# A change to a kernel

A Trainium2 kernel in Tile for eight cores. Each change is traced through the code before it is run; then its result is given, and at the end why.

## The inputs

From the reference program:

~~~python
D_MODEL = 1024
BATCH = 1
SEQ = 256
DEPTH = 2
CHUNK = 64
WINDOW = 128
WIN_CHUNKS = WINDOW // CHUNK
WIN_KEYS = WIN_CHUNKS * CHUNK
ATTN_WIDTH = D_MODEL // 2
POOL_WIDTH = D_MODEL - ATTN_WIDTH
HEAD_DIM = 64
N_Q_HEADS = ATTN_WIDTH // HEAD_DIM
N_KV_HEADS = 2
Q_PER_KV = N_Q_HEADS // N_KV_HEADS
KV_WIDTH = N_KV_HEADS * HEAD_DIM
POOL_WINDOWS = (2, 4, 8, 16)
N_POOL_GROUPS = len(POOL_WINDOWS)
POOL_GROUP_WIDTH = POOL_WIDTH // N_POOL_GROUPS
IN_WIDTH = ATTN_WIDTH + 2 * KV_WIDTH + POOL_WIDTH
D_FF = 2816
N_EXPERTS = 8
TOP_K = 2
N_DENSE = (DEPTH + 1) // 2
N_MOE = DEPTH // 2
RMS_EPS = 1e-6
kernel_name = "hybrid_swa_sink_pool_moe_sandwich"
_drawn_inputs = setup_float32
def setup_float32(seed: int = 0) -> dict:
    key = jax.random.key(0)
    ks = jax.random.split(key, 20)
    f = jnp.float32
    def nrm(k, shape, fan_in):
        return jax.random.normal(k, shape, f) * (fan_in ** -0.5)
    def gain(k, shape):
        return 1.0 + 0.1 * jax.random.normal(k, shape, f)
    return {
        "x": jax.random.normal(ks[0], (BATCH, SEQ, D_MODEL), f),
        "pre_mix_gain": gain(ks[1], (DEPTH, D_MODEL)),
        "w_in": nrm(ks[2], (DEPTH, D_MODEL, IN_WIDTH), D_MODEL),
        "attn_sinks": jax.random.normal(ks[3], (DEPTH, N_Q_HEADS), f),
        "pool_w": nrm(ks[4], (DEPTH, N_POOL_GROUPS, POOL_GROUP_WIDTH, POOL_GROUP_WIDTH), POOL_GROUP_WIDTH),
        "pool_scale": gain(ks[5], (DEPTH, POOL_WIDTH)),
        "attn_out_gain": gain(ks[6], (DEPTH, ATTN_WIDTH)),
        "pool_out_gain": gain(ks[7], (DEPTH, POOL_WIDTH)),
        "w_out": nrm(ks[8], (DEPTH, D_MODEL, D_MODEL), D_MODEL),
        "post_mix_gain": gain(ks[9], (DEPTH, D_MODEL)),
        "pre_ffn_gain": gain(ks[10], (DEPTH, D_MODEL)),
        "post_ffn_gain": gain(ks[11], (DEPTH, D_MODEL)),
        "dense_w_gate": nrm(ks[12], (N_DENSE, D_MODEL, D_FF), D_MODEL),
        "dense_w_up": nrm(ks[13], (N_DENSE, D_MODEL, D_FF), D_MODEL),
        "dense_w_down": nrm(ks[14], (N_DENSE, D_FF, D_MODEL), D_FF),
        "moe_router": nrm(ks[15], (N_MOE, D_MODEL, N_EXPERTS), D_MODEL),
        "moe_w_gate": nrm(ks[16], (N_MOE, N_EXPERTS, D_MODEL, D_FF), D_MODEL),
        "moe_w_up": nrm(ks[17], (N_MOE, N_EXPERTS, D_MODEL, D_FF), D_MODEL),
        "moe_w_down": nrm(ks[18], (N_MOE, N_EXPERTS, D_FF, D_MODEL), D_FF),
    }
def setup_float32(seed=0):
    import zlib
    import numpy as np
    out = dict(_drawn_inputs(seed))
    spreads = {}
    factors = {}
    for name, (base, spread) in spreads.items():
        noise = np.random.default_rng([zlib.crc32(name.encode()), seed]).standard_normal(out[name].shape)
        drawn = base * np.exp(spread * noise) if base else spread * noise
        out[name] = __import__('jax').numpy.asarray(drawn.astype(out[name].dtype))
    for name, factor in factors.items():
        out[name] = (out[name] * factor).astype(out[name].dtype)
    return out
def setup_inputs():
    return {k: jnp.asarray(v).astype(jnp.bfloat16) for k, v in setup_float32(0).items()}
~~~

## The kernel

This version passes the check below.

~~~python
import ml_dtypes
import numpy as np
from concourse import bass, mybir
BF = mybir.dt.bfloat16
F16 = mybir.dt.float16
F32 = mybir.dt.float32
ACT = mybir.ActivationFunctionType
ALU = mybir.AluOpType
AX = mybir.AxisListType
C8 = ("core_a", "core_b", "hbm")
G8 = [list(range(8))]
EPS = 1e-6
CAP = 128
CAP_LOW = 96
FF = 2816
ASC = 2.0**-6
def input_shard_spec():
    return {
        "pool_w": (None, ("core_a", "core_b"), None, "hbm"),
        "pool_scale": (None, C8),
        "attn_sinks": (None, C8),
        "dense_w_gate": (None, None, C8),
        "dense_w_up": (None, None, C8),
        "dense_w_down": (None, C8, None),
        "moe_w_gate": (None, C8, None, None),
        "moe_w_up": (None, C8, None, None),
        "moe_w_down": (None, C8, None, None),
    }
def _tables():
    p = np.arange(128)
    bias = np.full((8, 128, 512), -1e30, np.float32)
    for h in range(8):
        slope = 2.0 ** -(h + 1)
        for a, off in ((0, 0), (1, 256)):
            nk = 128 if a == 0 else 256
            t = a * 128 + p[:, None]
            s = np.arange(nk)[None, :]
            n = t // 64
            ok = (s // 64 == n) | (s // 64 == n - 1)
            bias[h, :, off : off + nk] = np.where(ok, -slope * np.abs(t - s), -1e30)
    pt = np.zeros((8, 128, 384), np.float32)
    for c in range(8):
        w = (2, 4, 8, 16)[c // 2]
        t = np.arange(256)
        cnt = np.minimum(t + 1, w)
        m = ((t[None, :] - t[:, None] >= 0) & (t[None, :] - t[:, None] < w)) / cnt[None, :]
        m = m - np.eye(256)
        pt[c, :, 0:256] = m[0:128, :]
        pt[c, :, 256:384] = m[128:256, 128:256]
    c16 = np.zeros((128, 128 + 64 + 128), np.float32)
    c16[:, 0:128] = np.eye(128)
    for a in range(2):
        for i in range(16):
            c16[p % 16 == i, 128 + a * 32 + a * 16 + i] = 1.0 / ASC
    c16[:, 192:] = np.arange(128)[None, :] - 512
    cb = np.zeros((128, 512), np.float32)
    cb[:, 0:128] = (p[:, None] // 64) == (p[None, :] // 64)
    cb[:, 128:256] = (p[:, None] < p[None, :]) - 512.0 * np.eye(128)
    cb[:, 256:384] = 1.0
    cb[:, 384:] = ((p[:, None] % 32) == (p[None, :] % 32)) / 1024.0
    return (
        bias.astype(ml_dtypes.bfloat16),
        pt.astype(np.float16),
        c16.astype(np.float16),
        cb.astype(ml_dtypes.bfloat16),
        (np.arange(4)[:, None] == p[None, :] // 32).astype(ml_dtypes.bfloat16),
    )
def kernel(tc, ins, outs):
    nc = tc.nc
    out = outs[0]
    tb_bias, tb_pt, tb_16, tb_b, tb_j = [nc.inline_tensor(t, name=f"tab{i}") for i, t in enumerate(_tables())]
    pid = nc.sync.partition_id()
    with tc.sbuf_pool(name="sb", bufs=1) as sb, tc.psum_pool(name="ps", bufs=1) as ps, tc.manual_schedule():
        def bank(k, name, dt=F32, cols=512):
            return ps.tile([128, cols], dt, name=name, tag=f"b{k}")
        nc.scalar.preload_act_table_set("natural_log_exp_and_others")
        zt = sb.tile([128, 512], BF, name="zt")
        nc.vector.memset(zt[:], 0.0)
        epst = sb.tile([128, 1], F32, name="epst")
        nc.vector.memset(epst[:], EPS)
        eps4 = sb.tile([128, 4], F32, name="eps4")
        nc.vector.memset(eps4[:, 0:3], 0.0)
        nc.vector.memset(eps4[:, 3:4], EPS)
        def after(dma, ins):
            tc.add_manual_dep(
                dma.ins, ins.ins.name, mybir.DependencyInfo(mybir.DependencyClass.Sync, mybir.DependencyReason.DATA), reason="pacing"
            )
        x0 = sb.tile([128, 2, 1024], BF, name="x0", tag="big", bufs=2)
        xsrc = ins["x"][0].rearrange("(a p) d -> p a d", p=128)
        nc.sync.dma_start(out=x0[:, 0], in_=xsrc[:, 0])
        nc.scalar.dma_start(out=x0[:, 1], in_=xsrc[:, 1])
        c16 = sb.tile([128, 320], F16, name="c16")
        nc.scalar.dma_start(out=c16[:], in_=tb_16[:, :])
        ident = c16[:, 0:128]
        iota = c16[:, 192:320]
        gr = sb.tile([24, 128], BF, name="gr")
        gpy = sb.tile([128, 24], F32, name="gpy")
        nc.scalar.dma_start(out=gr[0:8], in_=ins["pre_mix_gain"][0].rearrange("(k p) -> k p", p=128))
        nc.gpsimd.dma_start(out=gr[8:24, 0:64], in_=ins["attn_out_gain"].rearrange("l (r p) -> (l r) p", p=64))
        nc.gpsimd.dma_start(out=gr[8:24, 64:128], in_=ins["pool_out_gain"].rearrange("l (r p) -> (l r) p", p=64))
        def load_win(l):
            w = sb.tile([128, 8, 320], BF, name=f"win{l}", tag="win", bufs=2)
            src = ins["w_in"][l].rearrange("(k p) f -> p k f", p=128)
            nc.sync.dma_start(out=w[:, :, 0:64], in_=src[:, :, bass.ds(pid * 64, 64)])
            nc.sync.dma_start(out=w[:, :, 64:128], in_=src[:, :, bass.ds((pid // 4) * 64 + 512, 64)])
            nc.sync.dma_start(out=w[:, :, 128:192], in_=src[:, :, bass.ds((pid // 4) * 64 + 640, 64)])
            win.append(w)
            return lambda: nc.sync.dma_start(out=w[:, :, 192:320], in_=src[:, :, bass.ds((pid // 2) * 128 + 768, 128)])
        def load_wout(l):
            w = sb.tile([128, 8, 1024], BF, name=f"wout{l}", tag="wout")
            wout.append(w)
            src = ins["w_out"][l].rearrange("(b r p) f -> b p r f", b=2, p=64)
            def part(q0, q1):
                return [
                    nc.sync.dma_start(out=w[b * 64 : (b + 1) * 64, q * 2 : q * 2 + 2], in_=src[b, :, q * 2 : q * 2 + 2])
                    for q in range(8)
                    for b in range(2)
                    if q0 <= q * 2 + b < q1
                ][0]
            return part
        win, wout, wout_rest = [], [], []
        load_win(0)()
        bias = sb.tile([128, 2, 256], BF, name="bias")
        nc.sync.dma_start(out=bias[:].rearrange("p a k -> p (a k)"), in_=tb_bias[bass.ds(pid, 1)].rearrange("o p f -> p (o f)"))
        pt = sb.tile([128, 384], F16, name="pt")
        nc.sync.dma_start(out=pt[:], in_=tb_pt[bass.ds(pid, 1)].rearrange("o p f -> p (o f)"))
        xo_b = sb.tile([128, 256], BF, name="xo_b")
        nc.sync.dma_start(out=xo_b[:], in_=ins["x"][0, bass.ds(pid * 32, 32)].rearrange("t (j c) -> j t c", j=4))
        c32 = sb.tile([128, 128], F32, name="c32")
        cb = sb.tile([128, 512], BF, name="cb")
        poolw = sb.tile([128, 2, 64], BF, name="poolw")
        psc = sb.tile([128, 2], F32, name="psc")
        snk = sb.tile([128, 2], F32, name="snk")
        wr = sb.tile([128, 8, 8], BF, name="wr")
        gL = {}
        with nc.allow_non_contiguous_dma(reason="small"):
            nc.gpsimd.dma_start(out=snk[:], in_=ins["attn_sinks"].rearrange("l o -> o l").broadcast_to([128, 2]))
            nc.gpsimd.dma_start(out=psc[64:128], in_=ins["pool_scale"].rearrange("l p -> p l"))
            nc.sync.dma_start(out=poolw[:], in_=ins["pool_w"].rearrange("l o p f -> p l (o f)"))
            nc.sync.dma_start(out=cb[:], in_=tb_b[:, :])
        indj = sb.tile([4, 128], BF, name="indj")
        nc.gpsimd.dma_start(out=indj[:], in_=tb_j[:, :])
        g4t = sb.tile([4, 4, 2, 256], BF, name="g4t", tag="mact")
        g4 = {}
        for i, key in enumerate(("post_mix_gain", "pre_ffn_gain", "post_ffn_gain", "pre_mix_gain")):
            g4[key] = g4t[:, i]
            nc.gpsimd.dma_start(out=g4[key], in_=ins[key].rearrange("l (j c) -> j l c", j=4))
        nc.gpsimd.tensor_copy(c32[:], cb[:, 384:512])
        def spread_gains(copy, k, *keys):
            pg = bank(k, f"pgain{keys[0][0]}{keys[0][1]}")
            g = sb.tile([128, len(keys), 256], BF, name=f"g_{keys[0][0]}{keys[0][1]}")
            for i, (key, l) in enumerate(keys):
                nc.tensor.matmul(pg[:, i * 256 : (i + 1) * 256], lhsT=indj[:], rhs=g4[key][:, l, :], start=True, stop=True)
                gL[key, l] = g[:, i, :]
            copy(g[:].rearrange("p i c -> p (i c)"), pg[:, 0 : len(keys) * 256])
        def late_loads():
            with nc.allow_non_contiguous_dma(reason="small"):
                nc.gpsimd.dma_start(out=wr[:], in_=ins["moe_router"][0].rearrange("(k p) e -> p k e", p=128))
        wout0_part = load_wout(0)
        wout0_part(0, 7)
        dg = sb.tile([128, 8, 352], BF, name="dg", tag="dgu", bufs=2)
        du = sb.tile([128, 8, 352], BF, name="du", tag="dgu", bufs=2)
        dd = sb.tile([128, 3, 1024], BF, name="dd", tag="dd")
        def load_dense(ins_after):
            after(wout0_part(7, 8), ins_after)
            nc.sync.dma_start(out=dg[:], in_=ins["dense_w_gate"][0].rearrange("(k p) f -> p k f", p=128))
            nc.sync.dma_start(out=du[:], in_=ins["dense_w_up"][0].rearrange("(k p) f -> p k f", p=128))
            nc.sync.dma_start(out=dd[:, 0:2], in_=ins["dense_w_down"][0, 0:256].rearrange("(k p) f -> p k f", p=128))
        CH = [(0, 6), (6, 12), (12, 17), (17, 22)]
        wg = sb.tile([128, 8, FF], BF, name="wg")
        wu = sb.tile([128, 8, FF], BF, name="wu")
        WD = [(0, 3, "wdp", 1), (3, 2, "dgu", 2), (5, 2, "dgu", 2), (7, 3, "dd", 1), (10, 2, "win", 2), (12, 2, "win", 2), (14, 8, "wout", 1)]
        wd, wtiles = {}, {}
        def moe_pieces():
            sg = ins["moe_w_gate"][0, 0].rearrange("(k p) f -> p k f", p=128)
            su = ins["moe_w_up"][0, 0].rearrange("(k p) f -> p k f", p=128)
            sd = ins["moe_w_down"][0, 0].rearrange("(k p) f -> p k f", p=128)
            for b, e in CH:
                f = slice(b * 128, e * 128)
                for w, src in ((wg, sg), (wu, su)):
                    for k in range(8):
                        yield nc.sync.dma_start(out=w[:, k, f], in_=src[:, k, f])
            for b, n, tag, nb in WD:
                w = sb.tile([128, n, 1024], BF, name=f"wd{b}", tag=tag, bufs=nb)
                wtiles[b] = w
                for i in range(n):
                    wd[b + i] = w[:, i]
            for c0, cn in RANGES:
                f = slice(c0, c0 + cn)
                for b, n, *_ in WD:
                    for i in range(0, n, 4):
                        e = min(n, i + 4)
                        yield nc.sync.dma_start(out=wtiles[b][:, i:e, f], in_=sd[:, b + i : b + e, f])
        pieces = moe_pieces()
        def prefetch(n, ins_after):
            for i in range(n):
                d = next(pieces, None)
                if d is not None and i == 0 and ins_after is not None:
                    after(d, ins_after)
        n_id = [0]
        def yg_of(l):
            return gpy[:, 8 + 8 * l : 16 + 8 * l]
        def t(shape, dt, tag):
            n_id[0] += 1
            return sb.tile(shape, dt, name=f"{tag}_{n_id[0]}", tag=tag)
        def bcast(dst, src, tag, **kw):
            with tc.collective(replica_groups=G8, shared_outs=[dst], sems=1) as cc:
                (r,) = cc.sems
                inc = cc.remote_dma_broadcast_einops(dst, src, remote_sem=r, **kw)
                cc.wait_inc(r, inc, acquire=[dst])
        def inv_sqrt(src, scale, shape, tag):
            ln = t(shape, F32, tag + "_ln")
            nc.scalar.activation(ln[:], src, ACT.Ln, scale=scale, bias=epst[:])
            r = t(shape, F32, tag)
            nc.scalar.activation(r[:], ln[:], ACT.Exp, scale=-0.5)
            return r
        def keep_warm(n, k):
            pw = bank(k, f"pw{n_id[0]}_{k}")
            n_id[0] += 1
            for _ in range(n):
                nc.tensor.matmul(pw[:], lhsT=zt[:, 0:128], rhs=zt[:], start=True, stop=True)
        def sum_sq(x, st, c):
            sq = t([128, 256], BF, "junk")
            nc.scalar.activation(sq[:], x, ACT.Square, accum_out=st[:, c : c + 1])
        def new_stats():
            return t([128, 4], F32, "stats")
        def post_and_pre(x_old, st, f, f_act, key, l, key2, l2):
            v = t([128, 256], F32, "v")
            nc.vector.tensor_tensor(v[:], f, gL[key, l], op=ALU.mult)
            sum_sq(f_act, st, 0)
            j2 = t([128, 256], BF, "junk2")
            nc.vector.scalar_tensor_tensor(j2[:], v[:], 2.0, x_old, op0=ALU.mult, op1=ALU.mult, accum_out=st[:, 1:2])
            sum_sq(v[:], st, 2)
            pss = bank(7, f"pss{n_id[0]}")
            nc.tensor.matmul(pss[:, 0:4], lhsT=c32[:, 0:128], rhs=st[:], start=True, stop=True)
            keep_warm(8, 3)
            r = inv_sqrt(pss[:, 0:1], 1.0, [128, 1], "rstd")
            sc = t([128, 4], F32, "sc")
            nc.vector.tensor_tensor(sc[:], pss[:, 0:4], eps4[:], op=ALU.add)
            mid = t([128, 1], F32, "mid")
            nc.vector.scalar_tensor_tensor(mid[:], sc[:, 2:3], r[:, 0:1], sc[:, 1:2], op0=ALU.mult, op1=ALU.add)
            ln2 = t([128, 1], F32, "ln2")
            nc.scalar.activation(ln2[:], mid[:], ACT.Ln, scale=r[:, 0:1], bias=sc[:, 3:4])
            r2 = t([128, 1], F32, "rstd2")
            nc.scalar.activation(r2[:], ln2[:], ACT.Exp, scale=-0.5)
            xn = t([128, 256], F32, f"x{key}{l}")
            nc.vector.scalar_tensor_tensor(xn[:], v[:], r[:, 0:1], x_old, op0=ALU.mult, op1=ALU.add)
            h = t([128, 256], F16, f"h{key2}{l2}")
            nc.vector.scalar_tensor_tensor(h[:], xn[:], r2[:, 0:1], gL[key2, l2], op0=ALU.mult, op1=ALU.mult)
            return xn, h
        def send_T(h, tag, on_sent):
            hT = t([128, 2, 128], F16, f"hTo{tag}")
            pT = [bank(6 + c2, f"pT{tag}{c2}", F16, 128) for c2 in range(2)]
            for c2 in range(2):
                nc.tensor.transpose(pT[c2][:, 0:128], h[:, c2 * 128 : (c2 + 1) * 128], ident)
            nc.vector.tensor_copy(hT[:, 0], pT[0][:, 0:128])
            on_sent(nc.scalar.copy(hT[:, 1], pT[1][:, 0:128]))
            if tag == "e":
                keep_warm(1, 3)
                return hT
            keep_warm(5 if tag == "f0" else 7, 3)
            hA = [sb.tile([128, 8, 128], F16, name=f"hA{tag}{c2}", tag="bigh", bufs=6) for c2 in range(2)]
            with tc.collective(replica_groups=G8, shared_outs=[hA[0][:], hA[1][:]], sems=2) as cc:
                incs = [
                    cc.remote_dma_broadcast_einops(hA[c2][:], hT[:, c2], remote_sem=cc.sems[c2], repeat="R p f -> S p R f")
                    for c2 in range(2)
                ]
                for c2 in range(2):
                    cc.wait_inc(cc.sems[c2], incs[c2], acquire=[hA[c2][:]])
            return hA
        KS = (0, 2, 4, 6, 1, 3, 5, 7)
        def mix(l, rhs, proj_vu, x_old, st, key2, l2):
            w = win[l]
            s2 = [bank((4, 6)[a], f"s{l}{a}") for a in range(2)]
            nc.vector.tensor_copy(bias[:, 0, 128:129], snk[:, l : l + 1])
            nc.vector.tensor_copy(bias[:, 1, 0:1], snk[:, l : l + 1])
            def add_bias():
                for a in range(2):
                    nk = 129 if a == 0 else 256
                    nc.tensor.matmul(s2[a][:, 0:nk], lhsT=ident, rhs=bias[:, a, 0:nk], start=True, stop=False)
            if l:
                add_bias()
            pq = bank(0, f"pq{l}")
            pk = bank(1, f"pk{l}")
            for k in KS:
                nc.tensor.matmul(pq[0:64, 0:256], lhsT=w[:, k, 0:64], rhs=rhs(k), start=(k == KS[0]), stop=(k == KS[-1]))
                nc.tensor.matmul(
                    pk[64:128, 0:256], lhsT=w[:, k, 64:128], rhs=rhs(k), start=(k == KS[0]), stop=(k == KS[-1]), tile_position=(0, 64)
                )
            if l == 0:
                add_bias()
            pvu = [bank(2 + a, f"pvu{l}{a}") for a in range(2)]
            proj_vu(pvu[0], w, 0, 0, 3)
            qT = t([64, 256], F16, "qT")
            kT = t([64, 256], F16, "kT")
            nc.scalar.activation(qT[:], pq[0:64, 0:256], ACT.Copy, scale=0.125)
            nc.vector.tensor_copy(kT[:], pk[64:128, 0:256])
            nc.tensor.matmul(s2[0][:, 0:128], lhsT=qT[:, 0:128], rhs=kT[:, 0:128], start=False, stop=True)
            nc.tensor.matmul(s2[1][:, 64:256], lhsT=qT[:, 128:256], rhs=kT[:, 64:256], start=False, stop=True)
            proj_vu(pvu[0], w, 0, 3, 8)
            proj_vu(pvu[1], w, 1, 0, 8)
            vu = t([128, 2, 192], F16, "vu")
            nm = t([128, 2], F32, "nm")
            for a in range(2):
                nk = 129 if a == 0 else 256
                nc.vector.reduce_max(nm[:, a : a + 1], s2[a][:, 0:nk], axis=AX.X, negate=True)
            e = t([128, 2, 256], F16, "e")
            den = t([128, 2], F32, "den")
            ri = t([128, 2], F32, "ri")
            pr = t([128, 2, 256], F16, "pr")
            for a in range(2):
                nk = 129 if a == 0 else 256
                nc.scalar.activation(e[:, a, 0:nk], s2[a][:, 0:nk], ACT.Exp, bias=nm[:, a : a + 1], accum_out=den[:, a : a + 1])
            nc.vector.tensor_copy(vu[:, 0], pvu[0][:, 0:192])
            nc.scalar.copy(vu[:, 1], pvu[1][:, 0:192])
            for a in range(2):
                nc.vector.reciprocal(ri[:, a : a + 1], den[:, a : a + 1])
                nk = 128 * (a + 1)
                nc.vector.tensor_scalar(pr[:, a, 0:nk], e[:, a, 0:nk], ri[:, a : a + 1], None, op0=ALU.mult)
            ppool = bank(5, f"ppool{l}")
            nc.tensor.matmul(ppool[:, 0:256], lhsT=vu[:, 0, 64:192], rhs=pt[:, 0:256], start=True, stop=False)
            nc.tensor.matmul(ppool[:, 128:256], lhsT=vu[:, 1, 64:192], rhs=pt[:, 256:384], start=False, stop=True)
            ppT = [bank(4, f"ppT{l}0", F16, 384), bank(7, f"ppT{l}1", F16, 384)]
            pT = t([128, 384], F16, "pT")
            nc.tensor.transpose(ppT[0][:, 0:128], pr[:, 0, 0:128], ident)
            for b in range(2):
                nc.tensor.transpose(ppT[1][:, b * 128 : (b + 1) * 128], pr[:, 1, b * 128 : (b + 1) * 128], ident)
            pooled = t([128, 256], F16, "pooled")
            nc.scalar.copy(pooled[:], ppool[:, 0:256])
            nc.vector.tensor_copy(pT[:, 0:128], ppT[0][:, 0:128])
            nc.vector.tensor_copy(pT[:, 128:384], ppT[1][:, 0:256])
            y = t([128, 8, 32], F16, "y")
            yv = y[:].rearrange("p s t -> p (s t)")
            pyp = bank(5, f"pyp{l}")
            nc.tensor.matmul(pyp[64:128, 0:256], lhsT=poolw[:, l, :], rhs=pooled[:], start=True, stop=True)
            nc.scalar.activation(yv[64:128], pyp[64:128, 0:256], ACT.Copy, scale=psc[64:128, l : l + 1])
            if l == 0:
                sum_sq(x_old, st, 3)
            pya = bank(0, f"pya{l}")
            nc.tensor.matmul(pya[0:64, 0:128], lhsT=vu[:, 0, 0:64], rhs=pT[:, 0:128], start=True, stop=True)
            nc.tensor.matmul(pya[0:64, 128:256], lhsT=vu[64:128, 0, 0:64], rhs=pT[64:128, 128:256], start=True, stop=False)
            nc.tensor.matmul(pya[0:64, 128:256], lhsT=vu[:, 1, 0:64], rhs=pT[:, 256:384], start=False, stop=True)
            sent = nc.vector.tensor_copy(yv[0:64], pya[0:64, 0:256])
            if l == 0:
                load_dense(sent)
                spread_gains(nc.vector.tensor_copy, 4, ("post_mix_gain", 0), ("pre_ffn_gain", 0))
                spread_gains(nc.scalar.copy, 6, ("post_ffn_gain", 0), ("pre_mix_gain", 1))
            else:
                prefetch(12, sent)
            keep_warm(7, 3)
            yr = t([128, 8, 32], F16, "yr")
            bcast(yr[:], y[:], f"y{l}", rearrange="R p S f -> S p R f")
            if l == 0:
                late_loads()
            sq = t([128, 8, 32], BF, "ysq")
            nc.scalar.activation(sq[:], yr[:], ACT.Square)
            ygd = t([128, 8, 32], F16, "ygd")
            nc.vector.tensor_tensor(ygd[:], yr[:], yg_of(l).unsqueeze(2).broadcast_to([128, 8, 32]), op=ALU.mult)
            pss = bank(7, f"pyss{l}")
            for r in range(8):
                for j in range(4):
                    nc.tensor.matmul(
                        pss[j * 32 : (j + 1) * 32, 0:2],
                        lhsT=sq[:, r, :],
                        rhs=cb[:, 0:128:127],
                        start=(r == 0),
                        stop=(r == 7),
                        tile_position=(0, j * 32),
                    )
            po = [bank(1 + b, f"po{l}{b}") for b in range(2)]
            for r in range(8):
                for j in range(4):
                    for b in range(2):
                        nc.tensor.matmul(
                            po[b][j * 32 : (j + 1) * 32, 0:256],
                            lhsT=ygd[b * 64 : (b + 1) * 64, r, :],
                            rhs=wout[l][b * 64 : (b + 1) * 64, r, j * 256 : (j + 1) * 256],
                            start=(r == 0),
                            stop=(r == 7),
                            tile_position=(b * 64, j * 32),
                        )
            rs = inv_sqrt(pss[:, 0:2], 1.0 / 512, [128, 2], "yrs")
            f = t([128, 256], F32, "f")
            nc.scalar.activation(f[:], po[0][:, 0:256], ACT.Copy, scale=rs[:, 0:1])
            f2 = t([128, 256], F32, "f2")
            nc.vector.scalar_tensor_tensor(f2[:], po[1][:, 0:256], rs[:, 1:2], f[:], op0=ALU.mult, op1=ALU.add)
            keep_warm(5, 3)
            return post_and_pre(x_old, st, f2[:], f2[:], "post_mix_gain", l, key2, l2)
        RANGES = ((0, 512), (512, 256), (768, 256))
        def exchange_sum(emit, tag, pfs):
            rv = [sb.tile([128, 2, n], F16, name=f"rv{tag}{q}", tag="bigh", bufs=6) for q, (_, n) in enumerate(RANGES)]
            with tc.collective(replica_groups=G8, shared_outs=[r[:] for r in rv], sems=3) as cc:
                incs = []
                for q in range(3):
                    part = emit(q)
                    incs.append(
                        cc.remote_dma_broadcast_einops(
                            rv[q][:], part[:], remote_sem=cc.sems[q], rearrange="R (S i) a f -> S (R i) a f"
                        )
                    )
                for q in range(3):
                    cc.wait_inc(cc.sems[q], incs[q], acquire=[rv[q][:]])
            for q, (c0, n) in enumerate(RANGES):
                for a in range(2):
                    for j in range(n // 256):
                        jj = c0 // 256 + j
                        for pf in pfs:
                            nc.tensor.matmul(
                                pf[jj * 32 : (jj + 1) * 32, 0:256],
                                lhsT=c16[:, 128 + a * 32 : 160 + a * 32],
                                rhs=rv[q][:, a, j * 256 : (j + 1) * 256],
                                start=(a == 0),
                                stop=(a == 1),
                                tile_position=(0, jj * 32),
                            )
            return [pf[:, 0:256] for pf in pfs]
        ss0 = sb.tile([128, 2, 2], F32, name="ss0")
        ssum = sb.tile([128, 2], F32, name="ssum")
        hT0 = sb.tile([128, 8, 256], F16, name="hT0", tag="big", bufs=2)
        dr = sb.tile([128, 2, 128], F16, name="dr")
        for a in range(2):
            h0 = sb.tile([128, 2, 512], BF, name=f"h0{a}", tag="bigh", bufs=6)
            nc.scalar.activation(h0[:, 0], x0[:, a, 0:512], ACT.Square, accum_out=ss0[:, a, 0:1])
            nc.vector.scalar_tensor_tensor(
                h0[:, 1], x0[:, a, 512:1024], 1.0, x0[:, a, 512:1024], op0=ALU.mult, op1=ALU.mult, accum_out=ss0[:, a, 1:2]
            )
            nc.vector.tensor_tensor(ssum[:, a : a + 1], ss0[:, a, 0:1], ss0[:, a, 1:2], op=ALU.add)
        rs0 = [inv_sqrt(ssum[:, a : a + 1], 1.0 / 1024, [128, 1], f"rs0{a}") for a in range(2)]
        keep_warm(9, 6)
        pgr = bank(7, "pgr")
        nc.tensor.matmul(pgr[:, 0:24], lhsT=gr[:], rhs=ident[0:24, 0:24], start=True, stop=True)
        for a in range(2):
            nc.vector.tensor_scalar(dr[:, a], ident, rs0[a][:, 0:1], None, op0=ALU.mult)
        nc.vector.tensor_copy(gpy[:], pgr[:, 0:24])
        keep_warm(3, 6)
        for a in range(2):
            for b in range(2):
                pt0 = bank(a * 2 + b, f"pt0{a}{b}")
                for k in range(4):
                    nc.tensor.matmul(
                        pt0[:, k * 128 : (k + 1) * 128],
                        lhsT=x0[:, a, (b * 4 + k) * 128 : (b * 4 + k + 1) * 128],
                        rhs=dr[:, a],
                        start=True,
                        stop=True,
                    )
                nv = 4 if b == 0 else 2 * a
                if nv:
                    nc.vector.tensor_tensor(
                        hT0[:, b * 4 : b * 4 + nv, a * 128 : (a + 1) * 128],
                        pt0[:, 0 : nv * 128].rearrange("p (k f) -> p k f", k=nv),
                        gpy[:, b * 4 : b * 4 + nv].unsqueeze(2).broadcast_to([128, nv, 128]),
                        op=ALU.mult,
                    )
                if b == 1:
                    for k in range(nv, 4):
                        nc.scalar.activation(
                            hT0[:, 4 + k, a * 128 : (a + 1) * 128],
                            pt0[:, k * 128 : (k + 1) * 128],
                            ACT.Copy,
                            scale=gpy[:, 4 + k : 5 + k],
                        )
        def proj_vu0(pvu, w, a, k0, k1):
            for k in range(k0, k1):
                nc.tensor.matmul(
                    pvu[:, 0:192], lhsT=hT0[:, k, a * 128 : (a + 1) * 128], rhs=w[:, k, 128:320], start=(k == 0), stop=(k == 7)
                )
        st = new_stats()
        x1, h = mix(0, lambda k: hT0[:, k, :], proj_vu0, xo_b[:], st, "pre_ffn_gain", 0)
        def after_hf(i):
            after(nc.sync.dma_start(out=dd[0:96, 2], in_=ins["dense_w_down"][0, 256:352]), i)
            load_win(1)()
            spread_gains(nc.vector.tensor_copy, 1, ("post_mix_gain", 1), ("pre_ffn_gain", 1))
            spread_gains(nc.vector.tensor_copy, 2, ("post_ffn_gain", 1))
            wout_rest.append(load_wout(1))
            wout_rest[0](0, 6)
        hF = send_T(h, "f0", after_hf)
        st = new_stats()
        sum_sq(x1[:], st, 3)
        def nat(hA, k):
            j, c2 = k // 2, k % 2
            return hA[c2][:, :, j * 32 : (j + 1) * 32]
        nc.scalar.preload_act_table_set("silu_and_others")
        actT = sb.tile([128, 3, 256], F16, name="dact")
        pgu = [bank(3 + m, f"pgu{m}") for m in range(3)]
        def dense_gu(m, z, ks):
            n = 128 if m < 2 else 96
            for k in ks:
                nc.tensor.matmul(
                    pgu[m][0:n, z * 256 : (z + 1) * 256],
                    lhsT=(dg, du)[z][:, k, m * 128 : m * 128 + n],
                    rhs=nat(hF, k),
                    start=(k == KS[0]),
                    stop=(k == KS[-1]),
                )
        for m in range(3):
            dense_gu(m, 0, KS[0:4])
        for m in range(3):
            n = 128 if m < 2 else 96
            dense_gu(m, 0, KS[4:8])
            dense_gu(m, 1, KS)
            th = t([128, 256], F32, "th")
            nc.scalar.activation(th[0:n], pgu[m][0:n, 0:256], ACT.Silu)
            for a in range(2):
                nc.vector.scalar_tensor_tensor(
                    actT[0:n, m, a * 128 : (a + 1) * 128].rearrange("p (r i) -> p r i", r=8),
                    th[0:n].rearrange("p (r b i) -> p b r i", r=8, b=2)[:, a],
                    ASC,
                    pgu[m][0:n, 256:512].rearrange("p (r b i) -> p b r i", r=8, b=2)[:, a],
                    op0=ALU.mult,
                    op1=ALU.mult,
                )
        def dense_part(q):
            c0, cn = RANGES[q]
            part = sb.tile([128, 2, cn], F16, name=f"part0{q}", tag="bigh", bufs=6)
            pd = [bank((0, 6, 0)[q] + a, f"pd{a}{q}") for a in range(2)]
            for ms in ((0, 1), (2,)):
                for a in range(2):
                    for m in ms:
                        n = 128 if m < 2 else 96
                        nc.tensor.matmul(
                            pd[a][:, 0:cn],
                            lhsT=actT[0:n, m, a * 128 : (a + 1) * 128],
                            rhs=dd[0:n, m, c0 : c0 + cn],
                            start=(m == 0),
                            stop=(m == 2),
                        )
            nc.vector.tensor_copy(part[:, 0], pd[0][:, 0:cn])
            sent = nc.scalar.copy(part[:, 1], pd[1][:, 0:cn])
            if q == 2:
                nc.scalar.preload_act_table_set("natural_log_exp_and_others")
                after(wout_rest[0](6, 8), sent)
                prefetch(5, None)
                keep_warm(5, 3)
            return part
        f, f_act = exchange_sum(dense_part, "0", [bank(2, "pf0"), bank(4, "pf0b")])
        keep_warm(4, 3)
        x2, h = post_and_pre(x1[:], st, f, f_act, "post_ffn_gain", 0, "pre_mix_gain", 1)
        hM = send_T(h, "m1", lambda i: prefetch(10, i))
        st = new_stats()
        sum_sq(x2[:], st, 3)
        def proj_vu1(pvu, w, a, k0, k1):
            for k in KS[k0:k1]:
                j, c2 = k // 2, k % 2
                for r in range(4):
                    nc.tensor.matmul(
                        pvu[r * 32 : (r + 1) * 32, 0:192],
                        lhsT=hM[c2][:, a * 4 + r, j * 32 : (j + 1) * 32],
                        rhs=w[:, k, 128:320],
                        start=(k == KS[0]),
                        stop=(k == KS[-1]),
                        tile_position=(0, r * 32),
                    )
        x3, h = mix(1, lambda k: nat(hM, k), proj_vu1, x2[:], st, "pre_ffn_gain", 1)
        hTo = send_T(h, "e", lambda i: None)
        hall = sb.tile([128, 2, 1024], F16, name="hall", tag="big", bufs=2)
        mk = sb.tile([128, 2], BF, name="mk")
        ge = sb.tile([128, 2], F32, name="ge")
        with tc.collective(replica_groups=G8, shared_outs=[hall[:], mk[:], ge[:]], sems=3) as cc:
            inc0 = 0
            for j in range(4):
                inc0 += cc.remote_dma_broadcast_einops(
                    hall[:, :, j * 256 : (j + 1) * 256],
                    h[j * 32 : (j + 1) * 32, :],
                    remote_sem=cc.sems[0],
                    repeat="R (a i) c -> S (R i) a c",
                    sizes={"a": 2},
                )
            pl = bank(7, "pl")
            for k in range(8):
                j, c2 = k // 2, k % 2
                nc.tensor.matmul(pl[0:32, 0:8], lhsT=hTo[:, c2, j * 32 : (j + 1) * 32], rhs=wr[:, k, :], start=(k == 0), stop=(k == 7))
            keep_warm(9, 3)
            lg = sb.tile([32, 8], F32, name="lg")
            nc.vector.tensor_copy(lg[:], pl[0:32, 0:8])
            mx = sb.tile([32, 8], F32, name="mx")
            nc.vector.max(mx[:], lg[:])
            mkt = sb.tile([32, 8], BF, name="mkt")
            prefetch(200, nc.vector.tensor_scalar(mkt[:], lg[:], mx[:, 1:2], None, op0=ALU.is_ge))
            rr = {"rearrange": "R (a i) S -> S (R i) a", "sizes": {"a": 2}}
            inc1 = cc.remote_dma_broadcast_einops(mk[:], mkt[:], remote_sem=cc.sems[1], **rr)
            nmx = sb.tile([32, 1], F32, name="nmx")
            nc.vector.tensor_scalar(nmx[:], mx[:, 0:1], -1.0, None, op0=ALU.mult)
            ex = sb.tile([32, 8], F32, name="ex")
            nc.scalar.activation(ex[:], lg[:], ACT.Exp, bias=nmx[:])
            nc.scalar.preload_act_table_set("silu_and_others")
            gm = sb.tile([32, 8], F32, name="gm")
            dn = sb.tile([32, 1], F32, name="dn")
            nc.vector.scalar_tensor_tensor(gm[:], lg[:], mx[:, 1:2], ex[:], op0=ALU.is_ge, op1=ALU.mult, accum_out=dn[:])
            rdn = sb.tile([32, 1], F32, name="rdn")
            nc.vector.reciprocal(rdn[:], dn[:])
            gt = sb.tile([32, 8], F32, name="gt")
            nc.vector.tensor_scalar(gt[:], gm[:], rdn[:, 0:1], None, op0=ALU.mult)
            inc2 = cc.remote_dma_broadcast_einops(ge[:], gt[:], remote_sem=cc.sems[2], **rr)
            cc.wait_inc(cc.sems[1], inc1, acquire=[mk[:]])
            cc.wait_inc(cc.sems[0], inc0, acquire=[hall[:]])
            cc.wait_inc(cc.sems[2], inc2, acquire=[ge[:]])
        pos = bank(7, "ppos")
        nc.tensor.matmul(pos[:, 0:2], lhsT=cb[:, 128:256], rhs=mk[:], start=True, stop=False)
        nc.tensor.matmul(pos[:, 1:2], lhsT=cb[:, 256:384], rhs=mk[:, 0:1], start=False, stop=True)
        for a in range(2):
            nc.tensor.matmul(pos[:, 2:3], lhsT=cb[:, 256:384], rhs=mk[:, a : a + 1], start=(a == 0), stop=(a == 1))
        cnt = sb.tile([128, 1], mybir.dt.int32, name="cnt")
        nc.vector.tensor_copy(cnt[:], pos[:, 2:3])
        pqs = {}
        def open_pq(k, qa):
            b = bank(k, f"pq{k}")
            c = 0
            for q, a in qa:
                n = RANGES[q][1]
                pqs[q, a] = b[:, c : c + n]
                c += n
            nc.tensor.matmul(b[:, 0:c], lhsT=zt[:, 0:128], rhs=zt[:, 0:c], start=True, stop=False)
        open_pq(0, ((0, 0),))
        open_pq(1, ((0, 1),))
        open_pq(2, ((1, 0), (1, 1)))
        open_pq(3, ((2, 0),))
        sel = sb.tile([128, 2, CAP], F16, name="sel")
        selg = sb.tile([128, 2, CAP], F16, name="selg")
        for a in range(2):
            nc.vector.tensor_scalar(sel[:, a], iota[:, 0:CAP], pos[:, a : a + 1], None, op0=ALU.is_equal)
        hg = sb.tile([128, 8, CAP], F16, name="hg", tag="big", bufs=2)
        for b in range(4):
            pg = bank(4 + b if b < 3 else 6, f"pg{b}")
            for k in range(2):
                for a in range(2):
                    nc.tensor.matmul(
                        pg[:, k * CAP : (k + 1) * CAP],
                        lhsT=hall[:, a, (b * 2 + k) * 128 : (b * 2 + k + 1) * 128],
                        rhs=sel[:, a],
                        start=(a == 0),
                        stop=(a == 1),
                    )
            (nc.scalar.copy if b % 2 else nc.vector.tensor_copy)(
                hg[:, b * 2 : b * 2 + 2].rearrange("p k c -> p (k c)"), pg[:, 0 : 2 * CAP]
            )
        for a in range(2):
            nc.vector.tensor_scalar(
                selg[:, a], iota[:, 0:CAP], pos[:, a : a + 1], ge[:, a : a + 1], op0=ALU.is_equal, op1=ALU.mult
            )
        posb = sb.tile([128, 2], F32, name="posb")
        nc.vector.tensor_scalar(posb[:], pos[:, 0:2], float(CAP), None, op0=ALU.subtract)
        sT = sb.tile([128, 2, 128], F16, name="sT")
        psT = bank(7, "psT", F16, 256)
        for a in range(2):
            nc.tensor.transpose(psT[0:CAP, a * 128 : (a + 1) * 128], selg[:, a], ident)
        nc.vector.tensor_copy(sT[0:CAP].rearrange("p a c -> p (a c)"), psT[0:CAP, 0:256])
        act = sb.tile([128, 22, CAP], F16, name="mact", tag="mact")
        nc.gpsimd.memset(act[:, :, CAP_LOW:CAP], 0.0)
        def gate_up(cap):
            for gi in range(11):
                pgu = bank(4 + gi % 3, f"pgu{gi}m{cap}")
                for z, ww in ((0, wg), (1, wu)):
                    for q in range(2):
                        o = (gi * 2 + q) * 128
                        for k in range(8):
                            nc.tensor.matmul(
                                pgu[:, (z * 2 + q) * cap : (z * 2 + q + 1) * cap],
                                lhsT=ww[:, k, o : o + 128],
                                rhs=hg[:, k, 0:cap],
                                start=(k == 0),
                                stop=(k == 7),
                            )
                n = 2 * cap
                th = sb.tile([128, n], F32, name=f"mth{gi}_{cap}", tag="mth", bufs=2)
                nc.scalar.activation(th[:], pgu[:, 0:n], ACT.Silu)
                nc.vector.scalar_tensor_tensor(
                    act[:, gi * 2 : gi * 2 + 2, 0:cap],
                    th[:].rearrange("p (m c) -> p m c", m=2),
                    ASC,
                    pgu[:, n : 2 * n].rearrange("p (m c) -> p m c", m=2),
                    op0=ALU.mult,
                    op1=ALU.mult,
                )
        pys, yes = {}, {}
        def down(q, m0, m1):
            c0, cn = RANGES[q]
            for m in range(m0, m1):
                nc.tensor.matmul(
                    pys[q][0:CAP, 0:cn], lhsT=act[:, m], rhs=wd[m][:, c0 : c0 + cn], start=(m == 0), stop=(m == 21)
                )
        def evac(q):
            cn = RANGES[q][1]
            yes[q] = sb.tile([128, cn], F16, name=f"ye{q}", tag="ye", bufs=3)
            nc.vector.tensor_copy(yes[q][0:CAP], pys[q][0:CAP, 0:cn])
        n_slots = nc.values_load(
            cnt[0:1, 0:1], min_val=0, max_val=256, skip_runtime_bounds_check_because="a count over 256 tokens"
        )
        pys[0] = bank(7, "py0")
        with tc.If(n_slots > CAP_LOW) as cmp:
            gate_up(CAP)
            down(0, 0, 22)
        with cmp.Else():
            gate_up(CAP_LOW)
            down(0, 0, 22)
        def overflow_and_down1():
            with tc.If(n_slots > CAP) as cmp:
                sel2 = sb.tile([128, 2, 128], F16, name="sel2")
                hg2 = sb.tile([128, 8, 128], F16, name="hg2", tag="bigh", bufs=6)
                sT2 = sb.tile([128, 2, 128], F16, name="sT2")
                for a in range(2):
                    nc.vector.tensor_scalar(sel2[:, a], iota, posb[:, a : a + 1], None, op0=ALU.is_equal)
                with tc.For_i(0, 8) as i:
                    pg = bank(5, "pg2")
                    for a in range(2):
                        nc.tensor.matmul(
                            pg[:, 0:128],
                            lhsT=hall[:, a, bass.ds(i * 128, 128)],
                            rhs=sel2[:, a],
                            start=(a == 0),
                            stop=(a == 1),
                        )
                    nc.vector.tensor_copy(hg2[:, bass.ds(i, 1)].rearrange("p o c -> p (o c)"), pg[:, 0:128])
                for a in range(2):
                    nc.vector.tensor_scalar(
                        sel2[:, a], iota, posb[:, a : a + 1], ge[:, a : a + 1], op0=ALU.is_equal, op1=ALU.mult
                    )
                psT2 = bank(5, "psT2", F16, 256)
                for a in range(2):
                    nc.tensor.transpose(psT2[:, a * 128 : (a + 1) * 128], sel2[:, a], ident)
                nc.vector.tensor_copy(sT2[:].rearrange("p a c -> p (a c)"), psT2[:, 0:256])
                act2 = sb.tile([128, 22, 128], F16, name="act2")
                with tc.For_i(0, 22) as i:
                    pgu2 = bank(5, "pgu2")
                    for z, ww in ((0, wg), (1, wu)):
                        for k in range(8):
                            nc.tensor.matmul(
                                pgu2[:, z * 128 : (z + 1) * 128],
                                lhsT=ww[:, k, bass.ds(i * 128, 128)],
                                rhs=hg2[:, k],
                                start=(k == 0),
                                stop=(k == 7),
                            )
                    sg2 = t([128, 128], F32, "sg2")
                    nc.scalar.activation(sg2[:], pgu2[:, 0:128], ACT.Silu)
                    nc.vector.scalar_tensor_tensor(
                        act2[:, bass.ds(i, 1)].rearrange("p o c -> p (o c)"), sg2[:], ASC, pgu2[:, 128:256], op0=ALU.mult, op1=ALU.mult
                    )
                ye2 = sb.tile([128, 1024], F16, name="ye2", tag="bigh", bufs=6)
                for hf in range(2):
                    py2 = bank(5, f"py2{hf}")
                    nc.tensor.matmul(py2[:], lhsT=zt[:, 0:128], rhs=zt[:], start=True, stop=False)
                    for w0, wn, *_ in WD:
                        with tc.For_i(0, wn) as i:
                            nc.tensor.matmul(
                                py2[:],
                                lhsT=act2[:, bass.ds(i + w0, 1)].rearrange("p o c -> p (o c)"),
                                rhs=wtiles[w0][:, bass.ds(i, 1), hf * 512 : (hf + 1) * 512].rearrange("p o f -> p (o f)"),
                                start=False,
                                stop=False,
                            )
                    nc.tensor.matmul(py2[:, 0:32], lhsT=zt[:, 0:128], rhs=zt[:, 0:32], start=False, stop=True)
                    nc.vector.tensor_copy(ye2[:, hf * 512 : (hf + 1) * 512], py2[:])
                for q, (c0, cn) in enumerate(RANGES):
                    for a in range(2):
                        nc.tensor.matmul(pqs[q, a], lhsT=sT2[:, a], rhs=ye2[:, c0 : c0 + cn], start=False, stop=False)
                down(1, 0, 22)
            with cmp.Else():
                down(1, 0, 22)
        def moe_part(q):
            cn = RANGES[q][1]
            if q == 0:
                pys[1] = bank(4, "py1")
                overflow_and_down1()
                evac(0)
                evac(1)
            elif q == 1:
                pys[2] = bank(5, "py2")
                down(2, 0, 4)
            else:
                down(2, 4, 22)
                evac(2)
            part = sb.tile([128, 2, cn], F16, name=f"part1{q}", tag="bigh", bufs=6)
            for a in range(2):
                nc.tensor.matmul(pqs[q, a], lhsT=sT[0:CAP, a], rhs=yes[q][0:CAP, :], start=False, stop=(q != 1 or a == 1))
            for a in range(2):
                if a:
                    nc.scalar.copy(part[:, a], pqs[q, a])
                else:
                    nc.vector.tensor_copy(part[:, a], pqs[q, a])
            if q == 2:
                nc.scalar.preload_act_table_set("natural_log_exp_and_others")
            return part
        open_pq(6, ((2, 1),))
        (f,) = exchange_sum(moe_part, "1", [bank(0, "pf1")])
        st = new_stats()
        sum_sq(f, st, 0)
        v = t([128, 256], F32, "v")
        nc.vector.tensor_tensor(v[:], f, gL["post_ffn_gain", 1], op=ALU.mult)
        pss = bank(7, "pssz")
        nc.tensor.matmul(pss[:, 0:1], lhsT=c32[:, 0:128], rhs=st[:, 0:1], start=True, stop=True)
        r = inv_sqrt(pss[:, 0:1], 1.0, [128, 1], "rstd")
        x4 = sb.tile([128, 256], BF, name="x4")
        nc.vector.scalar_tensor_tensor(x4[:], v[:], r[:, 0:1], x3[:], op0=ALU.mult, op1=ALU.add)
        ob = [sb.tile([128, 2, 512], BF, name=f"ob{hf}", tag="bigh", bufs=6) for hf in range(2)]
        with tc.collective(replica_groups=G8, shared_outs=[o[:] for o in ob], sems=2) as cc:
            incs = [0, 0]
            for j in range(4):
                incs[j // 2] += cc.remote_dma_broadcast_einops(
                    ob[j // 2][:, :, (j % 2) * 256 : (j % 2 + 1) * 256],
                    x4[j * 32 : (j + 1) * 32, :],
                    remote_sem=cc.sems[j // 2],
                    repeat="R (i a) c -> S (R i) a c",
                    sizes={"a": 2},
                )
            for hf in range(2):
                cc.wait_inc(cc.sems[hf], incs[hf], acquire=[ob[hf][:]])
        ov = out[0].rearrange("(p a) d -> p a d", a=2)
        for hf in range(2):
            (nc.scalar, nc.sync)[hf].dma_start(out=ov[:, :, hf * 512 : (hf + 1) * 512], in_=ob[hf][:])
~~~

## The check

Each version is built for the chip and then run in the instruction-level simulator with its race detector on. The run must end, and the outputs must be finite and agree with the reference within bounds. A version can fail by a data race, a semaphore race, a deadlock, NaN or inf, wrong values, a read of memory that it has not written, or a refusal by the build. The simulator fills memory that was never written with NaN and refuses most reads of bytes that still belong to an earlier tile. Tile gives a tile its slot at its first write; tiles of one tag take their slots in the order in which the code first writes them, while other ready work may be reordered; a deadlock over slots is found when the kernel is built.

## Change 1, to the kernel above

~~~diff
--- before.py
+++ after.py
@@ -615,24 +615,25 @@
         open_pq(1, ((0, 1),))
         open_pq(2, ((1, 0), (1, 1)))
         open_pq(3, ((2, 0),))
+        open_pq(6, ((2, 1),))
         sel = sb.tile([128, 2, CAP], F16, name="sel")
         selg = sb.tile([128, 2, CAP], F16, name="selg")
         for a in range(2):
             nc.vector.tensor_scalar(sel[:, a], iota[:, 0:CAP], pos[:, a : a + 1], None, op0=ALU.is_equal)
         hg = sb.tile([128, 8, CAP], F16, name="hg", tag="big", bufs=2)
-        for b in range(4):
-            pg = bank(4 + b if b < 3 else 6, f"pg{b}")
-            for k in range(2):
+        for b in range(2):
+            pg = bank(4 + b, f"pg{b}")
+            for k in range(4):
                 for a in range(2):
                     nc.tensor.matmul(
                         pg[:, k * CAP : (k + 1) * CAP],
-                        lhsT=hall[:, a, (b * 2 + k) * 128 : (b * 2 + k + 1) * 128],
+                        lhsT=hall[:, a, (b * 4 + k) * 128 : (b * 4 + k + 1) * 128],
                         rhs=sel[:, a],
                         start=(a == 0),
                         stop=(a == 1),
                     )
-            (nc.scalar.copy if b % 2 else nc.vector.tensor_copy)(
-                hg[:, b * 2 : b * 2 + 2].rearrange("p k c -> p (k c)"), pg[:, 0 : 2 * CAP]
+            (nc.scalar.copy if b else nc.vector.tensor_copy)(
+                hg[:, b * 4 : b * 4 + 4].rearrange("p k c -> p (k c)"), pg[:, 0 : 4 * CAP]
             )
         for a in range(2):
             nc.vector.tensor_scalar(
@@ -649,7 +650,7 @@
         nc.gpsimd.memset(act[:, :, CAP_LOW:CAP], 0.0)
         def gate_up(cap):
             for gi in range(11):
-                pgu = bank(4 + gi % 3, f"pgu{gi}m{cap}")
+                pgu = pys[1] if gi % 2 else bank(5, f"pgu{gi}m{cap}")
                 for z, ww in ((0, wg), (1, wu)):
                     for q in range(2):
                         o = (gi * 2 + q) * 128
@@ -687,14 +688,12 @@
             cnt[0:1, 0:1], min_val=0, max_val=256, skip_runtime_bounds_check_because="a count over 256 tokens"
         )
         pys[0] = bank(7, "py0")
-        with tc.If(n_slots > CAP_LOW) as cmp:
-            gate_up(CAP)
-            down(0, 0, 22)
-        with cmp.Else():
+        pys[1] = bank(4, "py1")
+        with tc.If(n_slots <= CAP_LOW):
             gate_up(CAP_LOW)
             down(0, 0, 22)
-        def overflow_and_down1():
-            with tc.If(n_slots > CAP) as cmp:
+        def overflow():
+            with tc.If(n_slots > CAP):
                 sel2 = sb.tile([128, 2, 128], F16, name="sel2")
                 hg2 = sb.tile([128, 8, 128], F16, name="hg2", tag="bigh", bufs=6)
                 sT2 = sb.tile([128, 2, 128], F16, name="sT2")
@@ -754,14 +753,16 @@
                 for q, (c0, cn) in enumerate(RANGES):
                     for a in range(2):
                         nc.tensor.matmul(pqs[q, a], lhsT=sT2[:, a], rhs=ye2[:, c0 : c0 + cn], start=False, stop=False)
-                down(1, 0, 22)
-            with cmp.Else():
-                down(1, 0, 22)
         def moe_part(q):
             cn = RANGES[q][1]
             if q == 0:
-                pys[1] = bank(4, "py1")
-                overflow_and_down1()
+                with tc.If(n_slots > CAP_LOW) as cmp:
+                    gate_up(CAP)
+                    down(0, 0, 22)
+                    overflow()
+                    down(1, 0, 22)
+                with cmp.Else():
+                    down(1, 0, 22)
                 evac(0)
                 evac(1)
             elif q == 1:
@@ -781,7 +782,6 @@
             if q == 2:
                 nc.scalar.preload_act_table_set("natural_log_exp_and_others")
             return part
-        open_pq(6, ((2, 1),))
         (f,) = exchange_sum(moe_part, "1", [bank(0, "pf1")])
         st = new_stats()
         sum_sq(f, st, 0)
~~~

### Trace

1. Hunks in order.
 - Hunk 1 moves `open_pq(6, ((2, 1),))` to just after `open_pq(3, ...)` (bank 6). It also regroups the gather from four half-bank tiles on banks 4, 5, 6, 6 to two full-bank tiles on banks 4 and 5, with `hg` written four k at a time.
 - Hunk 2: `pgu` becomes `pys[1] if gi % 2 else bank(5, ...)`, leaving bank 6 out.
 - Hunk 3: `pys[1] = bank(4, "py1")` is made before the first branch. The first branch becomes `If(n_slots <= CAP_LOW)` with no Else, and `overflow_and_down1` becomes `overflow`.
 - Hunk 4: `down(1)` and its Else leave the overflow function. `moe_part(0)` now holds `If(n_slots > CAP_LOW)` with `gate_up(CAP)`, `down(0)`, a nested `overflow()` and `down(1)`; its Else holds only `down(1)`.
 - Hunk 5 removes the late `open_pq(6)`.

2. Bank 6 earlier. Who holds tag b6 before the new place? `send_T(h, "e", ...)` makes `pTe0` on bank 6. Its one reader is `nc.vector.tensor_copy(hT[:, 0], pT[0][:, 0:128])`, which precedes in code and feeds the router. The slot is then free, and Tile orders the first write of `pq6` after that release. From there to `part[:, a]` at q=2, does anything else ask for b6? The gather uses 4 and 5, gate_up 4 and 5, overflow 5, `py0` and `psT` 7, `py2` 5, `pf1` 0, and `pssz` 7. None does, so no tile waits on the long-lived bank 6.

3. Accumulation in bank 6. `open_pq` writes zeros with `start=True, stop=False` over columns 0:256. Later come overflow's matmul, if taken, and `sT` with `start=False`. By the Trainium skill's PSUM page, a matmul without the first flag adds where the bit is set. The opener set the bits on columns 0:256 of all four quadrants, and no other start lands in bank 6. The sum is preserved.

4. Gather. For b=0, k=0..3 the columns are 0:128 up to 384:512, with `hall` blocks 0..3. For b=1 the blocks are 4..7, and the last lhsT slice is 896:1024. The width is 512 fp32, exactly 2 KiB, one bank. Each k group is a start on a=0 and an add on a=1. The next start clears bits of the bank but not data, and the earlier group is already complete. Copies: b=0 by VectorE to `hg[:, 0:4]`, b=1 by ScalarE to `hg[:, 4:8]`, each 512 elements, and `pg[:, 0 : 4 * CAP]` matches. All eight k of `hg` are written before gate_up.

5. `pg0` on bank 4 is released after its copy, and `py1` is next on b4. Its first write is in gate_up at gi=1 of the first If. Does any b4 tile come later than `py1`? None after the change, since the even gi take bank 5. So `py1` may live until `evac(1)` with no slot cycle.

6. gate_up by hand, cap 96. gi=0: `pgu0m96` on bank 5, columns 0:384, then Silu reads 0:192 and VectorE multiplies 192:384. gi=1: `pys[1]`, same columns. gi=2: a new bank 5 tile, which waits for gi=0's VectorE read. gi=3: `pys[1]` again. Can PE overwrite before Silu or the multiply of gi=1 is done? It is one tile, so Tile's tracking puts PE's write after both reads. The same tracking serialises same-bank accesses of two engines. gi=9 is the last in `pys[1]`; gi=10 uses bank 5. With cap 128 the columns reach 512, still one bank.

7. Then `down(1, 0, 22)` starts with `start=(m == 0)` on `pys[1][0:CAP, 0:256]`. Are leftover gate values added in? The start flag clears the bits of the bank over the written quadrants, all four for 128 rows, and overwrites. Old columns 256:512 stay but `evac(1)` reads only 0:256. The write waits for gi=9's readers, as same-tile tracking requires.

8. Both runtime paths.
 - Count 80: the first If runs gate_up(96) and down(0). The second takes Else, down(1). `act` columns 96:128 come from the gpsimd memset, so `act[:, m]` is wholly written.
 - Count 100: the first If is skipped. The second runs gate_up(128), which writes every `act` column, then down(0). The nested If is false, then down(1).
 - Count 140: the same with overflow taken.
 In each path `pys[0]` and `pys[1]` are written before `evac(0)` and `evac(1)`. The conditions `<= 96` and `> 96` are complementary, so neither path leaves `act` unwritten or runs gate_up twice.

9. Is a first write inside an If with no Else a read hazard? At run time `py1` may get its first physical write in the second If. All reads of `pys[1]` there follow writes in the same gi trip, and `evac(1)` follows down(1) on either arm. The passing code already wrote `py0` and `py1` in branch arms and read them outside. The difference, an arm absent, leaves the slot assignment unchanged because the trace is static.

10. Overflow in its new place. `pg2`, `psT2`, `pgu2`, `py20` and `py21` ask for b5 after `pgu10m128`, whose readers are in the same outer arm. `py2` on b5 is first written at q=1. Order on b5: pg1, pgu*m96, pgu*m128, overflow tiles, py2. Each is released by code before the next, so no cycle. `pys[1]` is not touched by overflow. Overflow's own `act2` and `hg2` are separate from `act`.

11. Tag "bigh", six slots: the `rv1` tiles, then `hg2`, `ye2`, then the `part1` tiles. The order is unchanged, as neither gate_up nor down takes a "bigh" tile. "mth" has two slots; the sequence is cap 96 then cap 128, each read in its own trip. Names differ by cap, so no repeat.

12. Nesting: an If within an If arm, holding `For_i`. Else directly follows its own If, since the nested block closes before `down(1)`. The operator `<=` on the loaded value is new against `>`; its support lies in builder code not printed. `n_slots` is read once and compared three times. The work sits inside the collective block, where the old overflow If with its loops also sat, and no send is issued inside an arm. The arms' ACT work uses Silu, loaded by `preload_act_table_set("silu_and_others")` earlier, and the switch back comes at q=2.

13. `evac(0)` now comes after a longer PE stretch, but `py0` on b7 is wanted next only by `pssz`, after the exchange. `pos` on b7 is last read by `posb` and `selg`, before `psT`, so that chain is as before.

14. Weighing: no step ends in a fault. The riskiest new access is PE's reuse of `pys[1]` as gate scratch and then as the down accumulator. It is closed by same-tile tracking and by `start=(m == 0)`. The remaining doubt is the builder's handling of nested branches and `<=`. The forecast is a pass.

Verdict before the run: it passes the check (chance of passing: 82 in 100).

### Result

The version passed the check.

## Why change 1 passed

A near version deadlocked:

~~~text
concourse.bass_interp.DeadlockException: Deadlock detected!
Tile pgu1m128_1728 (needed by I-1729, InstMatmult from kernel.py::657) is waiting for a slot of tag 'b6' of pool 'ps' (bufs=1); all of that tag's slots are held by pq6_1683.
If the tiles on a line above must be live at the same time, raise bufs= for their tag or give some of them another tag.
Core 0, ins I-1730, InstMatmult from kernel.py::657 deadlocked waiting for instruction I-1729, InstMatmult from kernel.py::657 to start in instruction I-1730
Core 0, ins I-1731, InstMatmult from kernel.py::657 deadlocked waiting for instruction I-1730, InstMatmult from kernel.py::657 to start in instruction I-1731
[cut]
~~~

From that version to this one:

~~~diff
--- before.py
+++ after.py
@@ -616,4 +616,5 @@
         open_pq(2, ((1, 0), (1, 1)))
         open_pq(3, ((2, 0),))
+        open_pq(6, ((2, 1),))
         sel = sb.tile([128, 2, CAP], F16, name="sel")
         selg = sb.tile([128, 2, CAP], F16, name="selg")
@@ -650,5 +651,5 @@
         def gate_up(cap):
             for gi in range(11):
-                pgu = bank(5 + gi % 2, f"pgu{gi}m{cap}")
+                pgu = pys[1] if gi % 2 else bank(5, f"pgu{gi}m{cap}")
                 for z, ww in ((0, wg), (1, wu)):
                     for q in range(2):
@@ -782,5 +783,4 @@
                 nc.scalar.preload_act_table_set("natural_log_exp_and_others")
             return part
-        open_pq(6, ((2, 1),))
         (f,) = exchange_sum(moe_part, "1", [bank(0, "pf1")])
         st = new_stats()
~~~

The place most easily broken is the one-slot tag b6. `pq6` holds that slot from `open_pq(6, ((2, 1),))` until `part[:, a]` is copied at q=2. The change moves `gate_up(CAP)` into `moe_part(0)`, before that copy, so any b6 tile there waits for a release that comes only after it.

The near version did this. Its `5 + gi % 2` gives 6 at gi=1, and the message says `pgu1m128_1728` waits for a slot of tag 'b6' held by `pq6_1683`. The m96 calls stood before that version's opener, which fits m128 being named.

Here `pgu = pys[1] if gi % 2 else bank(5, f"pgu{gi}m{cap}")` keeps gate_up on banks 4 and 5. The odd trips reuse `py1`, whose tile() call stands before both branches and which takes its slot at its first write, gi=1 of the first branch, so the later odd trips ask for no further slot. `down(1, 0, 22)` then overwrites through `start=(m == 0)`, and nothing after `py1` asks for b4 before `evac(1)`.

The deciding rule is in the code and the message: with bufs=1, a tile cannot get its slot while an earlier tile of the tag still has a reader to come. The kernel before the change also used b6 in gate_up (`4 + gi % 3`), but both calls stood before its `open_pq(6, ...)`.

On a chip. No chip run of this version is shown, and a pass in the simulator leaves that open.

The trace in hindsight. The forecast was right. Step 2 decided it: it lists who asks for b6 between the opener and the q=2 copy and finds gate_up on 4 and 5 only; step 5 does the same for b4. No step that the forecast rests on is found false. Step 13's "longer PE stretch" holds only of the block inside `moe_part(0)`: gate_up, down(0), the overflow and down(1) stood before `evac(0)` in the earlier kernel too, so on each path the PE work before it is the same. Step 11 lists the "bigh" tiles in tile() order, while slots go by first write; when `shared_outs` counts as a write is not printed, so that order rests on a guess. Step 9 rests on "the trace is static", about the builder, and partly on what the passing code did. Step 12 left `<=` and the nested branch open; the pass settles that both build. The arms not chosen by the test's counts are not run.

To carry over. When a block that allocates from one-slot PSUM tags is moved past the opening of a long-lived accumulator, list every bank it asks for, with the loop's real numbers, and compare each with the tiles still awaiting a later reader.
